# A change to a kernel

A Trainium2 kernel in raw Bass. Each change is traced through the code before it is run; then its result is given, and at the end why.

## The inputs

From the reference program:

~~~python
D_MODEL = 1024
BATCH = 1
SEQ = 512
DEPTH = 1
D_LRU = 1024
LRU_HEADS = 16
LRU_HEAD_DIM = D_LRU // LRU_HEADS
CONV_WIDTH = 4
LRU_C = 8.0
D_POOL = 512
POOL_WINDOWS = (2, 4, 8, 16)
POOL_GROUPS = len(POOL_WINDOWS)
POOL_GROUP_DIM = D_POOL // POOL_GROUPS
D_IN = 2 * D_LRU + D_POOL + 2 * D_MODEL
N_GROUPS = 4
EXPERTS_PER_GROUP = 8
N_EXPERTS = N_GROUPS * EXPERTS_PER_GROUP
TOP_K_EXPERT = 2
D_EXPERT = 512
EXPERT_BLOCK = 256
PLE_DIM = 256
EPS = 1e-6
kernel_name = "hybrid_rglru_pool_hmoe_ple"
_drawn_inputs = setup_inputs
def setup_inputs(seed: int = 0) -> dict:
    key = jax.random.key(seed)
    ks = jax.random.split(key, 32)
    L, D = DEPTH, D_MODEL
    nrm = lambda k, shape, scale: jax.random.normal(k, shape, jnp.float32) * scale
    a_lo, a_hi = 0.9 ** (1.0 / LRU_C), 0.999 ** (1.0 / LRU_C)
    a0 = jax.random.uniform(ks[9], (L, D_LRU), jnp.float32, a_lo, a_hi)
    return {
        "x": nrm(ks[0], (BATCH, SEQ, D), 1.0),
        "p": nrm(ks[1], (DEPTH, BATCH, SEQ, PLE_DIM), 1.0),
        "norm_mix_g": 1.0 + nrm(ks[2], (L, D), 0.05),
        "w_in": nrm(ks[3], (L, D, D_IN), D ** -0.5),
        "conv_w": nrm(ks[4], (L, CONV_WIDTH, D_LRU), CONV_WIDTH ** -0.5),
        "conv_b": nrm(ks[5], (L, D_LRU), 0.02),
        "w_rg": nrm(ks[6], (L, LRU_HEADS, LRU_HEAD_DIM, LRU_HEAD_DIM), LRU_HEAD_DIM ** -0.5),
        "b_rg": nrm(ks[7], (L, D_LRU), 0.02),
        "w_ig": nrm(ks[8], (L, LRU_HEADS, LRU_HEAD_DIM, LRU_HEAD_DIM), LRU_HEAD_DIM ** -0.5),
        "b_ig": nrm(ks[10], (L, D_LRU), 0.02),
        "lru_lambda": jnp.log(a0) - jnp.log1p(-a0),
        "w_pool": nrm(ks[11], (L, POOL_GROUPS, POOL_GROUP_DIM, POOL_GROUP_DIM), POOL_GROUP_DIM ** -0.5),
        "pool_scale": 1.0 + nrm(ks[12], (L, D_POOL), 0.05),
        "w_up_a": nrm(ks[13], (L, D_LRU, D), D_LRU ** -0.5),
        "w_up_b": nrm(ks[14], (L, D_POOL, D), D_POOL ** -0.5),
        "w_out": nrm(ks[15], (L, D, D), D ** -0.5),
        "norm_ffn_g": 1.0 + nrm(ks[16], (L, D), 0.05),
        "w_router_group": nrm(ks[17], (L, D, N_GROUPS), D ** -0.5),
        "b_router_group": nrm(ks[18], (L, N_GROUPS), 0.01),
        "w_router_expert": nrm(ks[19], (L, D, N_EXPERTS), D ** -0.5),
        "b_router_expert": nrm(ks[20], (L, N_EXPERTS), 0.01),
        "w_gate_e": nrm(ks[21], (L, N_EXPERTS, D, D_EXPERT), D ** -0.5),
        "w_up_e": nrm(ks[22], (L, N_EXPERTS, D, D_EXPERT), D ** -0.5),
        "w_down_e": nrm(ks[23], (L, N_EXPERTS, D_EXPERT, D), D_EXPERT ** -0.5),
        "norm_ple_g": 1.0 + nrm(ks[24], (L, D), 0.05),
        "w_ple": nrm(ks[25], (L, PLE_DIM, D), PLE_DIM ** -0.5),
        "w_ple_gate": nrm(ks[26], (L, D, D), D ** -0.5),
        "final_norm_g": 1.0 + nrm(ks[27], (D,), 0.05),
    }
def setup_inputs(seed=0):
    import zlib
    import numpy as np
    out = dict(_drawn_inputs(seed))
    spreads = {}
    factors = {'b_rg': 23.68,
     'b_ig': 17.827,
     'b_router_group': 3.137,
     'b_router_expert': 3.835,
     'norm_ple_g': 6.846}
    for name, (base, spread) in spreads.items():
        noise = np.random.default_rng([zlib.crc32(name.encode()), seed]).standard_normal(out[name].shape)
        drawn = base * np.exp(spread * noise) if base else spread * noise
        out[name] = __import__('jax').numpy.asarray(drawn.astype(out[name].dtype))
    for name, factor in factors.items():
        out[name] = (out[name] * factor).astype(out[name].dtype)
    return out
~~~

## The kernel

This version passes the check below. Parts that the changes do not touch are left out, as marked.

~~~python
from contextlib import ExitStack
import concourse.bass as bass
from concourse import mybir
ALU = mybir.AluOpType
ACT = mybir.ActivationFunctionType
AX = mybir.AxisListType
F32 = mybir.dt.float32
BF16 = mybir.dt.bfloat16
I32 = mybir.dt.int32
U32 = mybir.dt.uint32
P = 128
EPS = 1e-6
LRU_C = 8.0
WINDOWS = (2, 4, 8, 16)
GELU_CUBIC = 0.044715
GELU_SCALE = 1.5957691216057308
SLOTS = 8
SLOT = 4096
C = 64
UNROLL = 8
BIG = 1e30
def build(nc, x, p, norm_mix_g, w_in, conv_w, conv_b, w_rg, b_rg, w_ig, b_ig, lru_lambda, w_pool, pool_scale,
          w_up_a, w_up_b, w_out, norm_ffn_g, w_router_group, b_router_group, w_router_expert, b_router_expert,
          w_gate_e, w_up_e, w_down_e, norm_ple_g, w_ple, w_ple_gate, final_norm_g, out):
    _, S, D = x.shape
    TT = S // P
    KD = D // P
    NX = conv_w.shape[2] // P
    NB = w_up_b.shape[1] // P
    NG = b_router_group.shape[1]
    NE = b_router_expert.shape[1]
    PG = NE // NG
    FE = w_gate_e.shape[3]
    KF = FE // P
    KP = p.shape[3] // P
    NL = NG + NE
    HALF = D // 2
    FAR = 4096
    assert NE % UNROLL == 0 and (3 * UNROLL) % SLOTS == 0 and S == 512 and D == 1024
    E_XA, E_XB, E_YA = (0, 1), 2, (3, 4)
    E_MERGE = SLOTS
    E_OUT = E_MERGE + 8
    E_EXP = E_OUT + 2
    SCRATCH_SLOT = 5
    y_rows = nc.dram_tensor("expert_rows", [2 * S, D], F32, kind="Internal").ap()
    ctx = ExitStack()
    with ctx:
        def sb(name, shape, dt=F32):
            return ctx.enter_context(nc.sbuf_tensor(name, shape, dt))
        def sem(name):
            return ctx.enter_context(nc.semaphore(name))
# ... lines 52 to 54 left out
        r3 = sb("r3", [P, KD * S])
        r4 = sb("r4", [P, NB * S])
# ... lines 57 to 62 left out
        u2 = r2[:, :].rearrange("p (i d) -> p i d", i=TT)
# ... lines 64 to 75 left out
        PAD = WINDOWS[-1]
        W = PAD + S
# ... lines 78 to 82 left out
        assert o <= 3 * SLOT
        sg_a = junk[:, :].rearrange("p (b t) -> p b t", b=2)
        sg_b = gain[:, :].rearrange("p (b t) -> p b t", b=2)
        yrow = r4[:, :].rearrange("p (b d) -> p b d", b=2)
        xT = junk[:, :].rearrange("p (b k c) -> p b k c", b=2, k=KD)
        hT = r3[:, 0:2 * KF * C].rearrange("p (b k c) -> p b k c", b=2, k=KF)
        o = 2 * KF * C
        sig = r3[:, o:o + 2 * KF * C].rearrange("p (b k c) -> p b k c", b=2, k=KF)
        o += 2 * KF * C
        pick = r3[:, o:o + 2 * TT * C].rearrange("p (b i c) -> p b i c", b=2, i=TT)
        o += 2 * TT * C
        yT = r3[:, o:o + KD * C].rearrange("p (k c) -> p k c", k=KD)
        o += KD * C
        pinfo = r3[:, o:o + 2 * TT * 2].rearrange("p (b i c) -> p b i c", b=2, i=TT)
        vecs = sb("vecs", [P, P])
        NV = 8 * NX + NB
        prm = sb("prm", [P, NV])
# ... lines 100 to 104 left out
        ident = sb("ident", [P, P])
        before = sb("before", [P, P], BF16)
        ones = sb("ones", [P, P], BF16)
        iota = sb("iota", [P, C])
        token = sb("token", [P, TT])
# ... lines 110 to 122 left out
        oh2 = sb("oh2", [P, TT, NE])
        routed = sb("routed", [P, TT, NE])
        routed_bf = sb("routed_bf", [P, TT, NE], BF16)
        place = sb("place", [P, NE + 1, TT])
        info = sb("info", [P, NE + 1, TT, 2])
        rounds_i = sb("rounds_i", [P, 1], I32)
        row_i = sb("row_i", [P, 4], U32)
        gate_c = sb("gate_c", [P, 4])
        bank = [ctx.enter_context(nc.psum_tensor(f"bank{b}", [P, 512], F32)) for b in range(8)]
        x_in = [sem(f"x_in{i}") for i in range(TT)]
# ... lines 133 to 137 left out
        const_ready = sem("const_ready")
        pool_step = sem("pool_step")
# ... lines 140 to 181 left out
        rounds_ready = sem("rounds_ready")
        next_round = sem("next_round")
        pick_ready = sem("pick_ready")
        xT_psum = sem("xT_psum")
        xT_ready = sem("xT_ready")
        info_psum = sem("info_psum")
        info_ready = sem("info_ready")
        gate_psum = sem("gate_psum")
        gate_up_psum = sem("gate_up_psum")
        sig_ready = sem("sig_ready")
        gated = sem("gated")
        hidden_ready = sem("hidden_ready")
        yT_psum = sem("yT_psum")
        yT_ready = sem("yT_ready")
        y_psum = sem("y_psum")
        y_stored = sem("y_stored")
        rows_taken = sem("rows_taken")
        scattered = sem("scattered")
        row_free = sem("row_free")
# ... lines 201 to 210 left out
        def slots_at(n):
            return 16 * (n // SLOTS + (1 if n % SLOTS < SCRATCH_SLOT else 0))
# ... lines 213 to 215 left out
        NZ = len(ztiles)
        z_free = {"xa": conv_done, "xb": xb_copied, "ya": ya_used}
        def wslot(n, k):
            return ring[:, n % SLOTS, :].rearrange("p (k f) -> p k f", k=k)
        T_PLE = E_EXP
        T_PG = T_PLE + 1
# ... lines 222 to 233 left out
        def _(sp):
            for i in range(TT):
                sp.dma_start(xin[:, i, :], x[0, i * P:(i + 1) * P, :]).then_inc(x_in[i], 16)
            def entry(n, src, k):
                wait_read(n - SLOTS)
                dst = ring[:, n % SLOTS, 0:k * src.shape[2]].rearrange("p (k f) -> p k f", k=k)
                sp.dma_start(dst, src).then_inc(slot_full[n % SLOTS], 16)
            def wait_read(n):
                if 0 <= n < SCRATCH_SLOT:
                    sp.wait_ge(z_ready, 4 * (n + 1))
                elif E_MERGE <= n < E_OUT:
                    sp.wait_ge(merge_psum, 4 * ((n - E_MERGE) // 4 + 1))
                elif n >= E_OUT:
                    sp.wait_ge(out_psum, TT * (n - E_OUT + 1))
# ... lines 248 to 268 left out
            def load_expert(m, e):
                n, k, w = E_EXP + m, (KD, KD, KF)[m % 3], (w_gate_e, w_up_e, w_down_e)[m % 3]
                src = w[0, e].rearrange("(k p) n -> p k n", p=P) if isinstance(e, int) else \
                    w[0, bass.ds(e, 1)].rearrange("o (k p) n -> p (o k) n", p=P)
                sp.dma_start(wslot(n, k), src).then_inc(slot_full[n % SLOTS], 16)
# ... lines 274 to 279 left out
            with sp.Fori(0, rounds) as r:
                with sp.Fori(0, NE // UNROLL) as g:
                    it = sp.snap(r * (NE // UNROLL) + g)
                    n0 = sp.snap(it * UNROLL)
                    after_body = sp.snap((g * UNROLL + UNROLL) % NE)
                    def wait_expert_read(m):
                        q = m - SLOTS
                        sp.wait_ge((gate_psum, gate_up_psum, yT_psum)[q % 3], n0 + (q // 3 + 1))
                    for m in range(SLOTS, 3 * UNROLL):
                        wait_expert_read(m)
                        load_expert(m, g * UNROLL + m // 3)
# ... lines 291 to 312 left out
        def _(pool):
            steps = 0
            def after(ins):
                nonlocal steps
                steps += 1
                ins.then_inc(pool_step, 1)
                pool.wait_ge(pool_step, steps)
# ... lines 320 to 323 left out
            nc.gpsimd.affine_select(out=ident[:, :], in_=ident[:, :], compare_op=ALU.not_equal, fill=1.0, base=0,
                                    pattern=[[-1, P]], channel_multiplier=1).then_inc(const_ready, 1)
            nc.gpsimd.memset(diag[:, :, :, :], 0.0).then_inc(zero_ready, 1)
            nc.gpsimd.memset(eps[:, :], EPS).then_inc(const_ready, 1)
            nc.gpsimd.affine_select(out=before[:, :], in_=before[:, :], compare_op=ALU.is_gt, fill=0.0, base=0,
                                    pattern=[[1, P]], channel_multiplier=-1).then_inc(const_ready, 1)
            nc.gpsimd.memset(ones[:, :], 1.0).then_inc(const_ready, 1)
            nc.gpsimd.iota(iota[:, :], pattern=[[1, C]], base=0, channel_multiplier=0,
                           allow_small_or_imprecise_dtypes=True).then_inc(const_ready, 1)
            nc.gpsimd.iota(token[:, :], pattern=[[P, TT]], base=-FAR, channel_multiplier=1,
                           allow_small_or_imprecise_dtypes=True).then_inc(const_ready, 1)
            nc.gpsimd.memset(xbp[:, :, 0:PAD], 0.0).then_inc(pool_step, 1)
            nc.gpsimd.memset(wsum[:, :, 0:PAD], 0.0).then_inc(pool_step, 1)
            steps += 2
            pool.wait_ge(pool_step, steps)
            pool.wait_ge(prm_ready, 2)
            for g, w in enumerate(WINDOWS):
                pool.wait_ge(xb_copied, g + 1)
                src, b, s = xbp[:, g, :], 0, 1
                while s < w:
# ... lines 344 to 349 left out
                nc.gpsimd.tensor_tensor(xbp[:, g, PAD:W], dst[:, PAD:W], xbp[:, g, PAD:W],
                                        ALU.subtract).then_inc(pooled, 1)
                pool.wait_ge(pooled, g + 1)
            pool.wait_ge(rounds_ready, 1)
            rounds = pool.value_load(rounds_i[0:1, 0:1], min_val=1, max_val=S // C)
            pool.sem_inc(row_free, 2)
            last_row = pool.to_reg(2 * S - 1)
            with pool.Fori(0, rounds) as r:
                with pool.Fori(0, NE // UNROLL) as g:
                    n0 = pool.snap((r * (NE // UNROLL) + g) * UNROLL)
                    for m in range(UNROLL):
                        pool.wait_ge(y_stored, n0 * 2 + 2 * (m + 2))
                        pool.sem_inc(rows_taken, 1)
                        nc.gpsimd.indirect_dma_start(
                            out=y_rows[:, :], out_offset=bass.IndirectOffsetOnAxis(ap=row_i[0:C, m % 4:m % 4 + 1], axis=0),
                            in_=yrow[0:C, m % 2, :], in_offset=None, bounds_check=last_row,
                            oob_is_err=False).then_inc(scattered, 16)
                        pool.wait_ge(scattered, n0 * 16 + 16 * (m + 1))
                        pool.sem_inc(row_free, 1)
        @block.scalar
        def _(act):
            steps = 0
            def after(ins):
                nonlocal steps
                steps += 1
                ins.then_inc(act_chain, 1)
                act.wait_ge(act_chain, steps)
# ... lines 377 to 393 left out
            def norm(q, src):
                after(nc.scalar.activation(junk[:, :], src, ACT.Square, accum_out=ssq[:, q:q + 1]))
                nc.scalar.activation(std[:, q:q + 1], ssq[:, q:q + 1], ACT.Sqrt, bias=eps[:, 0:1],
                                     scale=1.0 / D).then_inc(std_done, 1)
            act.wait_ge(const_ready, 6)
            for i in range(TT):
                act.wait_ge(x_in[i], 16)
                norm(i, xin[:, i, :])
            def copy_transposed(q, dst, banks):
                i, h = q // 2, q % 2
                act.wait_ge(ut_psum, q + 1)
                dst_k = dst[:, 4 * h:4 * h + 4, (i % TT) * P:(i % TT + 1) * P]
                nc.scalar.activation(dst_k, bank[banks[q % 4]][:, :].rearrange("p (k t) -> p k t", k=4),
                                     ACT.Copy).then_inc(ut_ready, 1)
            for q in range(2 * TT):
                copy_transposed(q, uT, (4, 5, 6, 7))
# ... lines 410 to 412 left out
            def lru_gates(c):
                b = c % 2
                act.wait_ge(gates_psum, c + 1)
                if c >= 2:
                    act.wait_ge(scan_done, c - 1)
                after(nc.scalar.activation(lru_t[:, b, :], bank[4 + 2 * b][:, :], ACT.Sigmoid, bias=col(5, c)))
                nc.scalar.activation(lru_i[:, b, :], bank[5 + 2 * b][:, :], ACT.Sigmoid, bias=col(6, c)).then_inc(i_ready, 1)
                nc.scalar.activation(lru_t[:, b, :], lru_t[:, b, :], ACT.Tanh, scale=decay[:, c:c + 1]).then_inc(tanh_ready, 1)
                act.wait_ge(tanh_ready, c + 1)
                act.wait_ge(sqrt_free, c + 1)
                nc.scalar.activation(lru_t[:, b, :], lru_t[:, b, :], ACT.Sqrt, scale=-4.0).then_inc(sqrt_ready, 1)
            def pool_copy(g):
                t = NX + g
                act.wait_ge(z_ready, t + 1)
                nc.scalar.activation(xbp[:, g, PAD:W], bank[t % 4][:, :], ACT.Copy).then_inc(xb_copied, 1)
            def gelu(c):
                t = NX + NB + c
                b = c % 2
                act.wait_ge(z_ready, t + 1)
                if c >= 2:
                    act.wait_ge(ya_used, c - 1)
                nc.scalar.activation(gel[:, b, :], bank[t % 4][:, :], ACT.Square).then_inc(sq_ready, 1)
                act.wait_ge(garg_ready, c + 1)
                nc.scalar.activation(gel[:, b, :], gel[:, b, :], ACT.Sigmoid, scale=GELU_SCALE).then_inc(gsig_ready, 1)
            def pool_scaled(g):
                act.wait_ge(mixed, g + 1)
                nc.scalar.activation(hb[:, g, :], bank[4 + g][:, :], ACT.Copy,
                                     scale=prm[:, 8 * NX + g:8 * NX + g + 1]).then_inc(hb_ready, 1)
# ... lines 441 to 469 left out
            nc.scalar.activation(t4[:, 7, :], t4[:, 6, :], ACT.Exp).then_inc(eexp_ready, 1)
            act.wait_ge(rounds_ready, 1)
            rounds = act.value_load(rounds_i[0:1, 0:1], min_val=1, max_val=S // C)
            with act.Fori(0, rounds) as r:
                with act.Fori(0, NE // UNROLL) as g:
                    n0 = act.snap((r * (NE // UNROLL) + g) * UNROLL)
                    for m in range(UNROLL):
                        b = m % 2
                        act.wait_ge(gate_up_psum, n0 + (m + 1))
                        nc.scalar.activation(sig[:, b, :, :].rearrange("p k c -> p (k c)"), bank[2][:, 0:KF * C],
                                             ACT.Sigmoid).then_inc(sig_ready, 1)
                        act.wait_ge(yT_psum, n0 + (m + 1))
                        nc.scalar.activation(yT.rearrange("p k c -> p (k c)"), bank[4][:, 0:KD * C],
                                             ACT.Copy).then_inc(yT_ready, 1)
                        act.wait_ge(y_psum, n0 + (m + 1))
                        act.wait_ge(row_free, n0 + (m + 1))
                        nc.scalar.activation(yrow[0:C, b, 0:HALF], bank[5][0:C, :], ACT.Copy,
                                             scale=gate_c[0:C, m % 4:m % 4 + 1]).then_inc(y_stored, 1)
            for i in range(TT):
                for h in range(2):
                    q = 2 * i + h
                    act.wait_ge(ple_psum, q + 1)
                    nc.scalar.activation(ple[:, i, h * HALF:(h + 1) * HALF], bank[q % 4][:, :], ACT.Copy).then_inc(ple_ready, 1)
            act.dma_start(gain[:, :], norm_ple_g[0].partition_broadcast(P)).then_inc(gain_in, 16)
            for i in range(TT):
# ... lines 495 to 513 left out
        def _(dve):
            v = nc.vector
            steps = 0
            def after(ins):
                nonlocal steps
                steps += 1
                ins.then_inc(dve_chain, 1)
                dve.wait_ge(dve_chain, steps)
            def normalise(q, src, dst):
                dve.wait_ge(std_done, q + 1)
                after(v.reciprocal(rstd[:, q:q + 1], std[:, q:q + 1]))
                v.scalar_tensor_tensor(out=dst, in0=src, scalar=rstd[:, q:q + 1], in1=gain[:, :], op0=ALU.mult,
                                       op1=ALU.mult).then_inc(norm_done, 1)
            dve.wait_ge(gain_in, 16)
            for i in range(TT):
                normalise(i, xin[:, i, :], xin[:, i, :])
            dve.wait_ge(const_ready, 6)
            dve.wait_ge(vec_psum, 1)
            v.tensor_copy(prm[:, :], bank[0][:, 0:NV]).then_inc(prm_ready, 1)
            dve.wait_ge(prm_ready, 1)
# ... lines 534 to 551 left out
            def conv(c):
                z, y = bank[c % 4], xc[:, c % 2, :]
                dve.wait_ge(z_ready, c + 1)
                after(v.tensor_scalar(y, z[:, :], tap(3, c), col(4, c), ALU.mult, ALU.add))
                for d in (1, 2, 3):
                    ins = v.scalar_tensor_tensor(out=y[:, d:S], in0=z[:, 0:S - d], scalar=tap(3 - d, c), in1=y[:, d:S],
                                                 op0=ALU.mult, op1=ALU.add)
                    if d < 3:
                        after(ins)
                    else:
                        ins.then_inc(conv_done, 1)
# ... lines 563 to 575 left out
            def gelu(c):
                t, b = NX + NB + c, c % 2
                y, w = bank[t % 4], gel[:, b, :]
                dve.wait_ge(sq_ready, c + 1)
                after(v.tensor_scalar(w, w, GELU_CUBIC, 1.0, ALU.mult, ALU.add))
                v.tensor_tensor(w, w, y[:, :], ALU.mult).then_inc(garg_ready, 1)
                dve.wait_ge(gsig_ready, c + 1)
                v.tensor_tensor(w, w, y[:, :], ALU.mult).then_inc(ya_used, 1)
                dve.wait_ge(ya_used, c + 1)
                dve.wait_ge(scan_done, c + 1)
                v.tensor_tensor(ha[:, c, :], ha[:, c, :], w, ALU.mult).then_inc(ha_ready, 1)
# ... lines 587 to 616 left out
            def bc(ap, n):
                return ap.unsqueeze(2).to_broadcast([P, ap.shape[1], n])
            def first_max(scores, n, best, index, cands, onehot):
                after(v.tensor_reduce(best, scores, AX.X, ALU.max))
                after(v.tensor_tensor(cands, scores, bc(best, n), ALU.is_equal))
                after(v.scalar_tensor_tensor(out=cands, in0=cands, scalar=-float(C),
                                             in1=iota[:, 0:n].unsqueeze(1).to_broadcast([P, TT, n]),
                                             op0=ALU.mult, op1=ALU.add))
                after(v.tensor_reduce(index, cands, AX.X, ALU.min))
                after(v.tensor_tensor(onehot, cands, bc(index, n), ALU.is_equal))
# ... lines 627 to 654 left out
            after(v.tensor_tensor(cand[:, :, :], oh1[:, :, :], bc(t4[:, 10, :], NE), ALU.mult))
            after(v.tensor_tensor(el[:, :, :], oh2[:, :, :], bc(t4[:, 11, :], NE), ALU.mult))
            after(v.tensor_tensor(info_gate, cand[:, :, :], el[:, :, :], ALU.add))
            after(v.scalar_tensor_tensor(out=info_row, in0=oh2[:, :, :], scalar=float(S), in1=bc(token[:, :], NE),
                                         op0=ALU.mult, op1=ALU.add))
            after(v.tensor_copy(info[:, NE, :, :], info[:, 0, :, :]))
            dve.wait_ge(places_psum, 1)
# ... lines 662 to 667 left out
            def make_pick(b, e):
                where = place[:, e, :] if isinstance(e, int) else place[:, bass.ds(e, 1), :].rearrange("p o i -> p (o i)")
                v.tensor_tensor(pick[:, b, :, :], iota[:, :].unsqueeze(1).to_broadcast([P, TT, C]), bc(where, C),
                                ALU.is_equal).then_inc(pick_ready, 1)
            def make_info(b, e):
                src = info[:, e, :, :] if isinstance(e, int) else \
                    info[:, bass.ds(e, 1), :, :].rearrange("p o i c -> p (o i) c")
                v.tensor_copy(pinfo[:, b, :, :], src).then_inc(pick_ready, 1)
            def take_x(b):
                v.tensor_copy(xT[:, b, :, :].rearrange("p k c -> p (k c)"), bank[0][:, :]).then_inc(xT_ready, 1)
            def take_info(b4):
                v.tensor_scalar(row_i[0:C, b4:b4 + 1], bank[1][0:C, 0:1], float(FAR), None, ALU.add).then_inc(info_ready, 1)
                v.tensor_copy(gate_c[0:C, b4:b4 + 1], bank[1][0:C, 1:2]).then_inc(info_ready, 1)
            dve.wait_ge(rounds_ready, 1)
            make_pick(0, 0)
            make_info(0, 0)
            dve.wait_ge(xT_psum, 1)
            take_x(0)
            dve.wait_ge(info_psum, 1)
            take_info(0)
            dve.sem_inc(y_stored, 2)
            rounds = dve.value_load(rounds_i[0:1, 0:1], min_val=1, max_val=S // C)
            with dve.Fori(0, rounds) as r:
                with dve.Fori(0, NE // UNROLL) as g:
                    n0 = dve.snap((r * (NE // UNROLL) + g) * UNROLL)
                    for m in range(UNROLL):
                        b = m % 2
                        nxt = g * UNROLL + (m + 1)
                        make_pick(1 - b, nxt)
                        make_info(1 - b, nxt)
                        dve.wait_ge(sig_ready, n0 + (m + 1))
                        sg = sig[:, b, :, :].rearrange("p k c -> p (k c)")
                        v.tensor_tensor(sg, sg, bank[2][:, 0:KF * C], ALU.mult).then_inc(gated, 1)
                        dve.wait_ge(gated, n0 + (m + 1))
                        v.tensor_tensor(hT[:, b, :, :].rearrange("p k c -> p (k c)"), sg, bank[3][:, 0:KF * C],
                                        ALU.mult).then_inc(hidden_ready, 1)
                        dve.wait_ge(xT_psum, n0 + (m + 2))
                        take_x(1 - b)
                        dve.wait_ge(info_psum, n0 + (m + 2))
                        take_info((m + 1) % 4)
                        dve.wait_ge(y_psum, n0 + (m + 1))
                        dve.wait_ge(row_free, n0 + (m + 1))
                        v.tensor_scalar(yrow[0:C, b, HALF:D], bank[6][0:C, :], gate_c[0:C, m % 4:m % 4 + 1], None,
                                        ALU.mult).then_inc(y_stored, 1)
                dve.wait_ge(pick_ready, r * (2 * NE) + 2 * (NE + 1))
                v.tensor_scalar(place[:, :, :], place[:, :, :], -float(C), None, ALU.add).then_inc(next_round, 1)
                dve.wait_ge(next_round, r + 1)
            dve.wait_ge(pT_psum, 1)
# ... lines 716 to 737 left out
        def _(pe):
            def mm(*a, **k):
                return nc.tensor.matmul(*a, **k)
# ... lines 741 to 743 left out
            def transpose_rows(q, src, banks):
                i, h = q // 2, q % 2
                if h == 0:
                    pe.wait_ge(norm_done, i + 1)
                if q % (2 * TT) >= 4:
                    pe.wait_ge(ut_ready, q - 3)
                for k in range(4):
                    ins = nc.tensor.transpose(bank[banks[q % 4]][:, k * P:(k + 1) * P],
                                              src[:, i % TT, (4 * h + k) * P:(4 * h + k + 1) * P], ident[:, :])
                ins.then_inc(ut_psum, 1)
# ... lines 754 to 756 left out
            def lru_gates(c):
                pe.wait_ge(conv_done, c + 1)
                if c >= 2:
                    pe.wait_ge(i_ready, c - 1)
                if c == 0:
                    pe.wait_ge(lru_in, 16 * 9)
                for w in range(2):
                    ins = mm(bank[4 + 2 * (c % 2) + w][:, :], diag[:, c, w, :], xc[:, c % 2, :], start=True, stop=True)
                ins.then_inc(gates_psum, 1)
            def mix(g):
                pe.wait_ge(pooled, g + 1)
                if g == 0:
                    pe.wait_ge(i_ready, NX)
                mm(bank[4 + g][:, :], wpool[:, g, :], xbp[:, g, PAD:W], start=True, stop=True).then_inc(mixed, 1)
# ... lines 771 to 786 left out
            def product(out_, n, k_tiles, cols, rhs, done=None):
                w = wslot(n, KD) if k_tiles == KD else \
                    ring[:, n % SLOTS, 0:NB * HALF].rearrange("p (k f) -> p k f", k=NB)
                for k in range(k_tiles):
                    ins = mm(out_, w[:, k, cols], rhs[:, k, :], start=(k == 0), stop=(k == k_tiles - 1))
                return ins
# ... lines 793 to 827 left out
            def logits(i):
                pe.wait_ge(ut_ready, 2 * (TT + i + 1))
                for k in range(KD):
                    ins = mm(bank[4][:, i * 64:i * 64 + NL], u2T[:, k, i * P:(i + 1) * P], wrt[:, k, :],
                             start=(k == 0), stop=(k == KD - 1))
                return ins
# ... lines 834 to 837 left out
                    logits(i - 1)
            logits(TT - 1).then_inc(logits_psum, 1)
            pe.wait_ge(routed_ready, 1)
            pe.wait_ge(const_ready, 6)
            for i in range(TT):
                dst = bank[5][:, i * NE:(i + 1) * NE]
                mm(dst, before[:, :], routed_bf[:, i, :], start=True, stop=(i == 0))
                for j in range(i):
                    mm(dst, ones[:, :], routed_bf[:, j, :], start=False, stop=(j == i - 1))
            for i in range(TT):
                ins = mm(bank[5][:, TT * NE:(TT + 1) * NE], ones[:, :], routed_bf[:, i, :], start=(i == 0), stop=(i == TT - 1))
            ins.then_inc(places_psum, 1)
            def gather(b, tiles):
                for k in tiles:
                    for i in range(TT):
                        ins = mm(bank[0][:, k * C:(k + 1) * C], u2[:, i, k * P:(k + 1) * P], pick[:, b, i, :],
                                 start=(i == 0), stop=(i == TT - 1))
                return ins
            def gather_info(b):
                for i in range(TT):
                    ins = mm(bank[1][0:C, 0:2], pick[:, b, i, :], pinfo[:, b, i, :], start=(i == 0), stop=(i == TT - 1))
                ins.then_inc(info_psum, 1)
            pe.wait_ge(pick_ready, 2)
            gather(0, range(KD)).then_inc(xT_psum, 1)
            gather_info(0)
            rounds = pe.value_load(rounds_i[0:1, 0:1], min_val=1, max_val=S // C)
            with pe.Fori(0, rounds) as r:
                with pe.Fori(0, NE // UNROLL) as g:
                    it = pe.snap(r * (NE // UNROLL) + g)
                    n0 = pe.snap(it * UNROLL)
                    laps = pe.snap(it * (16 * 3 * UNROLL // SLOTS))
                    for m in range(UNROLL):
                        b = m % 2
                        pe.wait_ge(xT_ready, n0 + (m + 1))
                        for which in range(2):
                            n = E_EXP + 3 * m + which
                            pe.wait_ge(slot_full[n % SLOTS], laps + slots_at(n))
                            w = wslot(n, KD)
                            for f in range(KF):
                                for k in range(KD):
                                    ins = mm(bank[2 + which][:, f * C:(f + 1) * C], w[:, k, f * P:(f + 1) * P],
                                             xT[:, b, k, :], start=(k == 0), stop=(k == KD - 1))
                            ins.then_inc(gate_up_psum if which else gate_psum, 1)
                        pe.wait_ge(pick_ready, n0 * 2 + 2 * (m + 2))
                        gather(1 - b, range(6))
                        n = E_EXP + 3 * m + 2
                        pe.wait_ge(slot_full[n % SLOTS], laps + slots_at(n))
                        pe.wait_ge(hidden_ready, n0 + (m + 1))
                        w = wslot(n, KF)
                        for d in range(KD):
                            for k in range(KF):
                                ins = mm(bank[4][:, d * C:(d + 1) * C], w[:, k, d * P:(d + 1) * P], hT[:, b, k, :],
                                         start=(k == 0), stop=(k == KF - 1))
                        ins.then_inc(yT_psum, 1)
                        gather(1 - b, range(6, KD)).then_inc(xT_psum, 1)
                        pe.wait_ge(info_ready, n0 * 2 + 2 * (m + 1))
                        pe.wait_ge(y_stored, n0 * 2 + 2 * (m + 1))
                        pe.wait_ge(yT_ready, n0 + (m + 1))
                        gather_info(1 - b)
                        for d in range(KD):
                            ins = nc.tensor.transpose(bank[5 + d // 4][0:C, (d % 4) * P:(d % 4 + 1) * P], yT[:, d, :],
                                                      ident[:, :])
                        ins.then_inc(y_psum, 1)
            last = pe.snap(rounds * (16 * 3 * NE // SLOTS))
            pe.wait_ge(y_stored, rounds * (2 * NE) + 2)
            pe.wait_ge(info_ready, rounds * (2 * NE) + 2)
            pe.wait_ge(slot_full[s0], last + slots_at(T_PLE) + 16)
            for i in range(TT):
# ... lines 906 to 938 left out
_INS = ["x", "p", "norm_mix_g", "w_in", "conv_w", "conv_b", "w_rg", "b_rg", "w_ig", "b_ig", "lru_lambda", "w_pool",
        "pool_scale", "w_up_a", "w_up_b", "w_out", "norm_ffn_g", "w_router_group", "b_router_group", "w_router_expert",
        "b_router_expert", "w_gate_e", "w_up_e", "w_down_e", "norm_ple_g", "w_ple", "w_ple_gate", "final_norm_g"]
_OUTS = [((1, 512, 1024), "float32")]
def kernel(**inputs):
# ... lines 944 to 949 left out
    for name in _INS:
        a = _np.ascontiguousarray(inputs[name])
        arrays[f"in_{name}_dram"] = a
        args.append(nc.dram_tensor(f"in_{name}_dram", a.shape, _mybir.dt.from_np(a.dtype), kind="ExternalInput").ap())
    for i, (shape, dtype) in enumerate(_OUTS):
        dt = _mybir.dt.from_np(_np.dtype(dtype))
        args.append(nc.dram_tensor(f"out_{i}_dram", shape, dt, kind="ExternalOutput").ap())
# ... lines 957 to 961 left out
~~~

## The check

Each version is built for the chip and then run in the instruction-level simulator with its race detector on. The run must end, and the outputs must be finite and agree with the reference within bounds. A version can fail by a data race, a semaphore race, a deadlock, NaN or inf, wrong values, a read of memory that it has not written, or a refusal by the build. The simulator fills memory that was never written with NaN and refuses most reads of bytes that still belong to an earlier tile.

## Change 1, to the kernel above

~~~diff
--- before.py
+++ after.py
@@ -43,6 +43,7 @@
     E_EXP = E_OUT + 2
     SCRATCH_SLOT = 5
     y_rows = nc.dram_tensor("expert_rows", [2 * S, D], F32, kind="Internal").ap()
+    y_halves = y_rows.rearrange("r (h d) -> (r h) d", h=2)
     ctx = ExitStack()
     with ctx:
         def sb(name, shape, dt=F32):
@@ -83,17 +84,19 @@
         assert o <= 3 * SLOT
         sg_a = junk[:, :].rearrange("p (b t) -> p b t", b=2)
         sg_b = gain[:, :].rearrange("p (b t) -> p b t", b=2)
-        yrow = r4[:, :].rearrange("p (b d) -> p b d", b=2)
+        yrow = r4[:, 0:2 * HALF].rearrange("p (b d) -> p b d", b=2)
+        xrow = r4[:, 2 * HALF:3 * HALF]
         xT = junk[:, :].rearrange("p (b k c) -> p b k c", b=2, k=KD)
-        hT = r3[:, 0:2 * KF * C].rearrange("p (b k c) -> p b k c", b=2, k=KF)
-        o = 2 * KF * C
-        sig = r3[:, o:o + 2 * KF * C].rearrange("p (b k c) -> p b k c", b=2, k=KF)
-        o += 2 * KF * C
-        pick = r3[:, o:o + 2 * TT * C].rearrange("p (b i c) -> p b i c", b=2, i=TT)
-        o += 2 * TT * C
-        yT = r3[:, o:o + KD * C].rearrange("p (k c) -> p k c", k=KD)
-        o += KD * C
-        pinfo = r3[:, o:o + 2 * TT * 2].rearrange("p (b i c) -> p b i c", b=2, i=TT)
+        o = 0
+        def r3_part(n):
+            nonlocal o
+            o += n
+            return r3[:, o - n:o]
+        hT = r3_part(KF * C).rearrange("p (k c) -> p k c", k=KF)
+        sig = r3_part(FE // 2)
+        hid = r3_part(FE // 2)
+        pick = r3_part(2 * TT * C).rearrange("p (b i c) -> p b i c", b=2, i=TT)
+        pinfo = r3_part(2 * TT * 2).rearrange("p (b i c) -> p b i c", b=2, i=TT)
         vecs = sb("vecs", [P, P])
         NV = 8 * NX + NB
         prm = sb("prm", [P, NV])
@@ -126,6 +129,7 @@
         place = sb("place", [P, NE + 1, TT])
         info = sb("info", [P, NE + 1, TT, 2])
         rounds_i = sb("rounds_i", [P, 1], I32)
+        row_base = sb("row_base", [P, 1])
         row_i = sb("row_i", [P, 4], U32)
         gate_c = sb("gate_c", [P, 4])
         bank = [ctx.enter_context(nc.psum_tensor(f"bank{b}", [P, 512], F32)) for b in range(8)]
@@ -182,6 +186,8 @@
         rounds_ready = sem("rounds_ready")
         next_round = sem("next_round")
         pick_ready = sem("pick_ready")
+        xrow_psum = sem("xrow_psum")
+        xrow_ready = sem("xrow_ready")
         xT_psum = sem("xT_psum")
         xT_ready = sem("xT_ready")
         info_psum = sem("info_psum")
@@ -191,8 +197,8 @@
         sig_ready = sem("sig_ready")
         gated = sem("gated")
         hidden_ready = sem("hidden_ready")
-        yT_psum = sem("yT_psum")
-        yT_ready = sem("yT_ready")
+        hT_psum = sem("hT_psum")
+        hT_ready = sem("hT_ready")
         y_psum = sem("y_psum")
         y_stored = sem("y_stored")
         rows_taken = sem("rows_taken")
@@ -284,7 +290,7 @@
                     after_body = sp.snap((g * UNROLL + UNROLL) % NE)
                     def wait_expert_read(m):
                         q = m - SLOTS
-                        sp.wait_ge((gate_psum, gate_up_psum, yT_psum)[q % 3], n0 + (q // 3 + 1))
+                        sp.wait_ge((gate_psum, gate_up_psum, y_psum)[q % 3], n0 + (q // 3 + 1))
                     for m in range(SLOTS, 3 * UNROLL):
                         wait_expert_read(m)
                         load_expert(m, g * UNROLL + m // 3)
@@ -330,8 +336,12 @@
             nc.gpsimd.memset(ones[:, :], 1.0).then_inc(const_ready, 1)
             nc.gpsimd.iota(iota[:, :], pattern=[[1, C]], base=0, channel_multiplier=0,
                            allow_small_or_imprecise_dtypes=True).then_inc(const_ready, 1)
-            nc.gpsimd.iota(token[:, :], pattern=[[P, TT]], base=-FAR, channel_multiplier=1,
+            nc.gpsimd.iota(token[:, :], pattern=[[2 * P, TT]], base=-FAR, channel_multiplier=2,
                            allow_small_or_imprecise_dtypes=True).then_inc(const_ready, 1)
+            nc.gpsimd.memset(row_base[0:C, :], float(FAR)).then_inc(const_ready, 1)
+            pool.wait_ge(const_ready, 7)
+            nc.gpsimd.memset(row_base[C:P, :], float(FAR + 1)).then_inc(const_ready, 1)
+            pool.wait_ge(const_ready, 8)
             nc.gpsimd.memset(xbp[:, :, 0:PAD], 0.0).then_inc(pool_step, 1)
             nc.gpsimd.memset(wsum[:, :, 0:PAD], 0.0).then_inc(pool_step, 1)
             steps += 2
@@ -353,16 +363,16 @@
             pool.wait_ge(rounds_ready, 1)
             rounds = pool.value_load(rounds_i[0:1, 0:1], min_val=1, max_val=S // C)
             pool.sem_inc(row_free, 2)
-            last_row = pool.to_reg(2 * S - 1)
+            last_row = pool.to_reg(4 * S - 1)
             with pool.Fori(0, rounds) as r:
                 with pool.Fori(0, NE // UNROLL) as g:
                     n0 = pool.snap((r * (NE // UNROLL) + g) * UNROLL)
                     for m in range(UNROLL):
-                        pool.wait_ge(y_stored, n0 * 2 + 2 * (m + 2))
+                        pool.wait_ge(y_stored, n0 + (m + 2))
                         pool.sem_inc(rows_taken, 1)
                         nc.gpsimd.indirect_dma_start(
-                            out=y_rows[:, :], out_offset=bass.IndirectOffsetOnAxis(ap=row_i[0:C, m % 4:m % 4 + 1], axis=0),
-                            in_=yrow[0:C, m % 2, :], in_offset=None, bounds_check=last_row,
+                            out=y_halves, out_offset=bass.IndirectOffsetOnAxis(ap=row_i[:, m % 4:m % 4 + 1], axis=0),
+                            in_=yrow[:, m % 2, :], in_offset=None, bounds_check=last_row,
                             oob_is_err=False).then_inc(scattered, 16)
                         pool.wait_ge(scattered, n0 * 16 + 16 * (m + 1))
                         pool.sem_inc(row_free, 1)
@@ -395,7 +405,7 @@
                 after(nc.scalar.activation(junk[:, :], src, ACT.Square, accum_out=ssq[:, q:q + 1]))
                 nc.scalar.activation(std[:, q:q + 1], ssq[:, q:q + 1], ACT.Sqrt, bias=eps[:, 0:1],
                                      scale=1.0 / D).then_inc(std_done, 1)
-            act.wait_ge(const_ready, 6)
+            act.wait_ge(const_ready, 8)
             for i in range(TT):
                 act.wait_ge(x_in[i], 16)
                 norm(i, xin[:, i, :])
@@ -470,21 +480,24 @@
             nc.scalar.activation(t4[:, 7, :], t4[:, 6, :], ACT.Exp).then_inc(eexp_ready, 1)
             act.wait_ge(rounds_ready, 1)
             rounds = act.value_load(rounds_i[0:1, 0:1], min_val=1, max_val=S // C)
+            def copy_rows(n):
+                act.wait_ge(xrow_psum, n)
+                nc.scalar.activation(xrow, bank[0][:, :], ACT.Copy).then_inc(xrow_ready, 1)
+            def copy_xT(b, n):
+                act.wait_ge(xT_psum, n)
+                nc.scalar.activation(xT[:, b, :, :].rearrange("p (h j) c -> p j h c", h=2),
+                                     bank[4][:, :].rearrange("p (j h c) -> p j h c", j=4, h=2), ACT.Copy).then_inc(xT_ready, 1)
+            copy_rows(1)
+            copy_xT(0, 1)
             with act.Fori(0, rounds) as r:
                 with act.Fori(0, NE // UNROLL) as g:
                     n0 = act.snap((r * (NE // UNROLL) + g) * UNROLL)
                     for m in range(UNROLL):
                         b = m % 2
                         act.wait_ge(gate_up_psum, n0 + (m + 1))
-                        nc.scalar.activation(sig[:, b, :, :].rearrange("p k c -> p (k c)"), bank[2][:, 0:KF * C],
-                                             ACT.Sigmoid).then_inc(sig_ready, 1)
-                        act.wait_ge(yT_psum, n0 + (m + 1))
-                        nc.scalar.activation(yT.rearrange("p k c -> p (k c)"), bank[4][:, 0:KD * C],
-                                             ACT.Copy).then_inc(yT_ready, 1)
-                        act.wait_ge(y_psum, n0 + (m + 1))
-                        act.wait_ge(row_free, n0 + (m + 1))
-                        nc.scalar.activation(yrow[0:C, b, 0:HALF], bank[5][0:C, :], ACT.Copy,
-                                             scale=gate_c[0:C, m % 4:m % 4 + 1]).then_inc(y_stored, 1)
+                        nc.scalar.activation(sig, bank[2][:, 0:FE // 2], ACT.Sigmoid).then_inc(sig_ready, 1)
+                        copy_rows(n0 + (m + 2))
+                        copy_xT(1 - b, n0 + (m + 2))
             for i in range(TT):
                 for h in range(2):
                     q = 2 * i + h
@@ -527,7 +540,7 @@
             dve.wait_ge(gain_in, 16)
             for i in range(TT):
                 normalise(i, xin[:, i, :], xin[:, i, :])
-            dve.wait_ge(const_ready, 6)
+            dve.wait_ge(const_ready, 8)
             dve.wait_ge(vec_psum, 1)
             v.tensor_copy(prm[:, :], bank[0][:, 0:NV]).then_inc(prm_ready, 1)
             dve.wait_ge(prm_ready, 1)
@@ -655,7 +668,7 @@
             after(v.tensor_tensor(cand[:, :, :], oh1[:, :, :], bc(t4[:, 10, :], NE), ALU.mult))
             after(v.tensor_tensor(el[:, :, :], oh2[:, :, :], bc(t4[:, 11, :], NE), ALU.mult))
             after(v.tensor_tensor(info_gate, cand[:, :, :], el[:, :, :], ALU.add))
-            after(v.scalar_tensor_tensor(out=info_row, in0=oh2[:, :, :], scalar=float(S), in1=bc(token[:, :], NE),
+            after(v.scalar_tensor_tensor(out=info_row, in0=oh2[:, :, :], scalar=2.0 * S, in1=bc(token[:, :], NE),
                                          op0=ALU.mult, op1=ALU.add))
             after(v.tensor_copy(info[:, NE, :, :], info[:, 0, :, :]))
             dve.wait_ge(places_psum, 1)
@@ -673,19 +686,15 @@
                 src = info[:, e, :, :] if isinstance(e, int) else \
                     info[:, bass.ds(e, 1), :, :].rearrange("p o i c -> p (o i) c")
                 v.tensor_copy(pinfo[:, b, :, :], src).then_inc(pick_ready, 1)
-            def take_x(b):
-                v.tensor_copy(xT[:, b, :, :].rearrange("p k c -> p (k c)"), bank[0][:, :]).then_inc(xT_ready, 1)
             def take_info(b4):
-                v.tensor_scalar(row_i[0:C, b4:b4 + 1], bank[1][0:C, 0:1], float(FAR), None, ALU.add).then_inc(info_ready, 1)
-                v.tensor_copy(gate_c[0:C, b4:b4 + 1], bank[1][0:C, 1:2]).then_inc(info_ready, 1)
+                v.tensor_scalar(row_i[:, b4:b4 + 1], bank[1][:, 0:1], row_base[:, 0:1], None, ALU.add).then_inc(info_ready, 1)
+                v.tensor_copy(gate_c[:, b4:b4 + 1], bank[1][:, 1:2]).then_inc(info_ready, 1)
             dve.wait_ge(rounds_ready, 1)
             make_pick(0, 0)
             make_info(0, 0)
-            dve.wait_ge(xT_psum, 1)
-            take_x(0)
             dve.wait_ge(info_psum, 1)
             take_info(0)
-            dve.sem_inc(y_stored, 2)
+            dve.sem_inc(y_stored, 1)
             rounds = dve.value_load(rounds_i[0:1, 0:1], min_val=1, max_val=S // C)
             with dve.Fori(0, rounds) as r:
                 with dve.Fori(0, NE // UNROLL) as g:
@@ -696,18 +705,17 @@
                         make_pick(1 - b, nxt)
                         make_info(1 - b, nxt)
                         dve.wait_ge(sig_ready, n0 + (m + 1))
-                        sg = sig[:, b, :, :].rearrange("p k c -> p (k c)")
-                        v.tensor_tensor(sg, sg, bank[2][:, 0:KF * C], ALU.mult).then_inc(gated, 1)
+                        v.tensor_tensor(hid, sig, bank[2][:, 0:FE // 2], ALU.mult).then_inc(gated, 1)
                         dve.wait_ge(gated, n0 + (m + 1))
-                        v.tensor_tensor(hT[:, b, :, :].rearrange("p k c -> p (k c)"), sg, bank[3][:, 0:KF * C],
-                                        ALU.mult).then_inc(hidden_ready, 1)
-                        dve.wait_ge(xT_psum, n0 + (m + 2))
-                        take_x(1 - b)
+                        v.tensor_tensor(hid, hid, bank[2][:, FE // 2:FE], ALU.mult).then_inc(hidden_ready, 1)
+                        dve.wait_ge(hT_psum, n0 + (m + 1))
+                        v.tensor_copy(hT.rearrange("p (h j) c -> p j h c", h=2),
+                                      bank[3][:, 0:FE // 2].rearrange("p (j h c) -> p j h c", j=2, h=2)).then_inc(hT_ready, 1)
                         dve.wait_ge(info_psum, n0 + (m + 2))
                         take_info((m + 1) % 4)
                         dve.wait_ge(y_psum, n0 + (m + 1))
                         dve.wait_ge(row_free, n0 + (m + 1))
-                        v.tensor_scalar(yrow[0:C, b, HALF:D], bank[6][0:C, :], gate_c[0:C, m % 4:m % 4 + 1], None,
+                        v.tensor_scalar(yrow[:, b, :], bank[5][:, :], gate_c[:, m % 4:m % 4 + 1], None,
                                         ALU.mult).then_inc(y_stored, 1)
                 dve.wait_ge(pick_ready, r * (2 * NE) + 2 * (NE + 1))
                 v.tensor_scalar(place[:, :, :], place[:, :, :], -float(C), None, ALU.add).then_inc(next_round, 1)
@@ -838,7 +846,7 @@
                     logits(i - 1)
             logits(TT - 1).then_inc(logits_psum, 1)
             pe.wait_ge(routed_ready, 1)
-            pe.wait_ge(const_ready, 6)
+            pe.wait_ge(const_ready, 8)
             for i in range(TT):
                 dst = bank[5][:, i * NE:(i + 1) * NE]
                 mm(dst, before[:, :], routed_bf[:, i, :], start=True, stop=(i == 0))
@@ -847,19 +855,27 @@
             for i in range(TT):
                 ins = mm(bank[5][:, TT * NE:(TT + 1) * NE], ones[:, :], routed_bf[:, i, :], start=(i == 0), stop=(i == TT - 1))
             ins.then_inc(places_psum, 1)
-            def gather(b, tiles):
-                for k in tiles:
-                    for i in range(TT):
-                        ins = mm(bank[0][:, k * C:(k + 1) * C], u2[:, i, k * P:(k + 1) * P], pick[:, b, i, :],
+            def gather(b):
+                for i in range(TT):
+                    for h in range(2):
+                        ins = mm(bank[0][h * C:(h + 1) * C, :], pick[:, b, i, :], u2[:, i, h * HALF:(h + 1) * HALF],
                                  start=(i == 0), stop=(i == TT - 1))
-                return ins
+                ins.then_inc(xrow_psum, 1)
             def gather_info(b):
                 for i in range(TT):
-                    ins = mm(bank[1][0:C, 0:2], pick[:, b, i, :], pinfo[:, b, i, :], start=(i == 0), stop=(i == TT - 1))
+                    for h in range(2):
+                        ins = mm(bank[1][h * C:(h + 1) * C, 0:2], pick[:, b, i, :], pinfo[:, b, i, :],
+                                 start=(i == 0), stop=(i == TT - 1))
                 ins.then_inc(info_psum, 1)
+            def transpose_x():
+                for j in range(4):
+                    ins = nc.tensor.transpose(bank[4][:, j * P:(j + 1) * P], xrow[:, j * P:(j + 1) * P], ident[:, :])
+                ins.then_inc(xT_psum, 1)
             pe.wait_ge(pick_ready, 2)
-            gather(0, range(KD)).then_inc(xT_psum, 1)
+            gather(0)
             gather_info(0)
+            pe.wait_ge(xrow_ready, 1)
+            transpose_x()
             rounds = pe.value_load(rounds_i[0:1, 0:1], min_val=1, max_val=S // C)
             with pe.Fori(0, rounds) as r:
                 with pe.Fori(0, NE // UNROLL) as g:
@@ -873,33 +889,35 @@
                             n = E_EXP + 3 * m + which
                             pe.wait_ge(slot_full[n % SLOTS], laps + slots_at(n))
                             w = wslot(n, KD)
-                            for f in range(KF):
-                                for k in range(KD):
-                                    ins = mm(bank[2 + which][:, f * C:(f + 1) * C], w[:, k, f * P:(f + 1) * P],
-                                             xT[:, b, k, :], start=(k == 0), stop=(k == KD - 1))
+                            for k in range(KD):
+                                for h in range(2):
+                                    ins = mm(bank[2][h * C:(h + 1) * C, which * (FE // 2):(which + 1) * (FE // 2)],
+                                             xT[:, b, k, :], w[:, k, h * (FE // 2):(h + 1) * (FE // 2)],
+                                             start=(k == 0), stop=(k == KD - 1))
                             ins.then_inc(gate_up_psum if which else gate_psum, 1)
                         pe.wait_ge(pick_ready, n0 * 2 + 2 * (m + 2))
-                        gather(1 - b, range(6))
+                        gather(1 - b)
+                        pe.wait_ge(hidden_ready, n0 + (m + 1))
+                        for j in range(2):
+                            ins = nc.tensor.transpose(bank[3][:, j * P:(j + 1) * P], hid[:, j * P:(j + 1) * P], ident[:, :])
+                        ins.then_inc(hT_psum, 1)
+                        pe.wait_ge(info_ready, n0 * 2 + 2 * (m + 1))
+                        gather_info(1 - b)
+                        pe.wait_ge(xrow_ready, n0 + (m + 2))
+                        transpose_x()
                         n = E_EXP + 3 * m + 2
                         pe.wait_ge(slot_full[n % SLOTS], laps + slots_at(n))
-                        pe.wait_ge(hidden_ready, n0 + (m + 1))
+                        pe.wait_ge(y_stored, n0 + (m + 1))
+                        pe.wait_ge(hT_ready, n0 + (m + 1))
                         w = wslot(n, KF)
-                        for d in range(KD):
-                            for k in range(KF):
-                                ins = mm(bank[4][:, d * C:(d + 1) * C], w[:, k, d * P:(d + 1) * P], hT[:, b, k, :],
+                        for k in range(KF):
+                            for h in range(2):
+                                ins = mm(bank[5][h * C:(h + 1) * C, :], hT[:, k, :], w[:, k, h * HALF:(h + 1) * HALF],
                                          start=(k == 0), stop=(k == KF - 1))
-                        ins.then_inc(yT_psum, 1)
-                        gather(1 - b, range(6, KD)).then_inc(xT_psum, 1)
-                        pe.wait_ge(info_ready, n0 * 2 + 2 * (m + 1))
-                        pe.wait_ge(y_stored, n0 * 2 + 2 * (m + 1))
-                        pe.wait_ge(yT_ready, n0 + (m + 1))
-                        gather_info(1 - b)
-                        for d in range(KD):
-                            ins = nc.tensor.transpose(bank[5 + d // 4][0:C, (d % 4) * P:(d % 4 + 1) * P], yT[:, d, :],
-                                                      ident[:, :])
                         ins.then_inc(y_psum, 1)
             last = pe.snap(rounds * (16 * 3 * NE // SLOTS))
-            pe.wait_ge(y_stored, rounds * (2 * NE) + 2)
+            pe.wait_ge(y_stored, rounds * NE + 1)
+            pe.wait_ge(xT_ready, rounds * NE + 1)
             pe.wait_ge(info_ready, rounds * (2 * NE) + 2)
             pe.wait_ge(slot_full[s0], last + slots_at(T_PLE) + 16)
             for i in range(TT):
~~~

### Trace

1. Hunks in order.
- `y_halves`: `y_rows` viewed as [2048, 512].
- `yrow` becomes [128, 2, 512], `xrow` is `r4[:, 1024:1536]`. `hT`, `sig` and `hid` are single buffers in `r3`; `yT` goes.
- New `row_base`; semaphores `xrow_psum`, `xrow_ready`, `hT_psum`, `hT_ready` replace `yT_*`.
- SP: the down slot waits on `y_psum`.
- Pool: `token` steps by 2; two `row_base` memsets; `const_ready` ends at 8.
- Pool scatter: 128 partitions, `y_stored >= n0+m+2`, bound 2047.
- ACT: `const_ready` 8; `copy_rows` (bank 0), `copy_xT` (bank 4); Sigmoid of `bank[2][:, 0:256]`.
- DVE: `const_ready` 8; scalar `2.0 * S`; `take_info` on 128 partitions; seed 1; `hid`, `hT` (bank 3), `yrow` (bank 5).
- PE: two-half `gather`, `gather_info`, `transpose_x`; gate and up both in bank 2; down in bank 5; tail waits.

2. Sizes. `r3` takes 256·3 + 512 + 16 = 1296 of 4096 columns, `r4` 1536 of 2048. Semaphores grow by two net. Each new matmul writes 64 partitions from 0 or 64 and at most 512 columns. Each DVE instruction has at most one PSUM input.

3. `const_ready`. Six Pool increments precede the first memset, which makes 7. `pool.wait_ge(const_ready, 7)` needs all seven and comes before the eighth is issued. The printed consumers wait for 8, the final value. Lines 741 to 743, PE's opening, are left out and untouched by the diff.

4. Accumulation flags. Do two groups open in one bank clear each other? The Trainium skill, page "PSUM — Partial Sum Buffer", states that a first matmul clears the bits of the bank only on the quadrants it writes, and that groups in different quadrants are independent. h=0 writes quadrants 0–1, h=1 quadrants 2–3, in banks 0, 1, 2 and 5. In bank 2 the up group starts at k=0 after the gate group ended at k=7; bits clear, data stays. That page also says matmuls complete in program order.

5. Layouts. `bank[0][h*64+c, f]` = x[c, 512h+f]. Transpose j gives `bank[4][p, 128j+64h+c]` = x[c, 512h+128j+p], k-tile 4h+j, which is `"p (h j) c"`. `hid[h*64+c, f]` is hidden column 256h+f; transpose j gives tile 2h+j, matching `hT`'s `(h j)` with j=2. Both agree with the weights' `(k p)`.

6. Row indices. `token` = 256i+2p−4096 = 2t−4096; a second choice adds 1024; `row_base` adds 4096 or 4097. Token 0, first choice: 0 and 1. Token 511, second choice: 2046 and 2047, inside `last_row`. An empty place gives 4096 or 4097, beyond the bound, with `oob_is_err=False`. Half-row 2(t+512)+h is row t+512, half h, the layout `y_rows` had before.

7. Counts, with N = n0+m from 0 to 32·rounds−1. `y_stored` starts at 1 and trip N raises it to N+2. Pool waits N+2: 2 at N=0, 15 at N=13. PE's down waits N+1: the seed at N=0, DVE's read of bank 5 from trip N−1 afterwards. The tail `rounds*NE+1` is 33 for one round, the value after N=31. `xT_ready` is 1 after the prologue and N+2 after trip N, so its tail value is also 33.

8. Deadlock, trip 0. PE gate/up needs `xT_ready` 1 (prologue). `gather` needs `pick_ready` 4, which DVE raises first in its trip. Sigmoid needs `gate_up_psum` 1, `copy_rows` `xrow_psum` 2, `hid` `sig_ready` 1. PE then raises `hT_psum` 1 and `info_psum` 2 without needing anything later from DVE. `transpose_x` needs `xrow_ready` 2, down needs `hT_ready` 1. Every wait has its producer upstream; trips 13 and 31 shift all values alike.

9. Bank 2, read against write. Sigmoid waits `gate_up_psum`, so both groups are complete. DVE reads after `sig_ready`, so ACT and DVE do not overlap there. Trip N+1's gate writes follow `pe.wait_ge(hidden_ready, n0 + (m + 1))`, and that increment follows the `gated` wait.

10. Single buffers.
- `sig`: Sigmoid N+1 waits `gate_up_psum` N+2, behind PE's `hidden_ready` N+1 wait, behind DVE's read.
- `hid`: DVE rewrites it after its own `hT_psum` wait, which the transposes raise.
- `hT`: DVE's copy in N+1 comes after `dve.wait_ge(y_psum, N+1)` in trip N, when down has read it.
- Bank 3: the transposes of N+1 follow `pe.wait_ge(hT_ready, N+1)`.

11. Bank 0, `xrow`, bank 4, `xT`. `gather` in trip N follows the `xrow_ready` N+1 wait of trip N−1 or the prologue. `copy_rows` N+2 overwrites `xrow`; ACT has already waited `xT_psum` N+1 in the previous `copy_xT`, which the reading transposes raise. `transpose_x` in trip N rewrites bank 4 after `pe.wait_ge(xT_ready, N+1)` at the trip's top. `copy_xT(1-b)` waits `xT_psum` N+2, raised by matmuls behind those of trip N−1 that read that half.

12. Prologue use of bank 4 and `xrow`. Bank 4 held the logits. `transpose_x` follows `pick_ready` 2, and `make_pick(0, 0)` follows DVE's self-waited `after` chain and `rounds_ready`; the lines reading the logits are left out. `xrow` lies in `r4`, first written after `xrow_psum` 1, behind all earlier PE work; `r4`'s earlier view is left out. ACT's Sigmoid read of bank 2 and its copies touch disjoint memory, so neighbours on that queue do not conflict.

13. Bank 1, `pick`, `pinfo`. `gather_info` N waits `info_ready` 2N+2, both reads of the previous `take_info`. `make_pick` in trip N+1 overwrites the half that PE read in trip N−1; DVE waited `info_psum` N+2 in trip N, raised after those reads.

14. `gate_c` read. The scale is read by DVE from a column DVE wrote one trip earlier. Is there a chain? `take_info` raises `info_ready` to 2N+2, PE waits that before down N, and DVE waits `y_psum` N+1.

15. `row_i` read by the scatter. The same chain continues through `y_stored` N+2. Column reuse: trip N+3 writes column N%4; DVE waited `row_free` N+3 in trip N+2, which with the seed 2 means scatter N has landed. `yrow[:, b]` in trip N waits `row_free` N+1, scatter N−2 complete. Consecutive scatters are separated by the `scattered` wait.

16. Ring slots. Down reads its slot until `y_psum` rises on the last matmul, and SP waits `y_psum` at `q // 3 + 1`. Lines 291 to 312 are left out; the diff changes nothing there.

17. Removed blocks. ACT's `y_psum` and `row_free` waits guarded its read of bank 5 and its write of `yrow`, both now DVE's. DVE's `xT_psum` wait guarded bank 0 and `xT`, now ACT's. The tail PE work gains `xT_ready`, covering the last reads of banks 0 and 4; `y_stored` covers banks 2, 3 and 5, `info_ready` bank 1.

18. Weighing. No printed line leads to a fault. The riskiest new accesses are the interleaved groups in bank 2, closed by `h * C` placing them on separate quadrants and by the `hidden_ready` wait, and the reuse of bank 4, closed by the `xT_ready` wait. The remaining risk sits in left-out lines. The version should pass.

Verdict before the run: it passes the check (chance of passing: 77 in 100).

### Result

The version passed the check.

## Why change 1 passed

A near version failed with a data race:

~~~text
RaceCondition: Serialization hazard (Pool instruction with Q7 core 0 writing SBUF partitions 64-79 then Pool instruction with Q7 core 4 writing SBUF partitions 64-79): the earlier instruction is Pool instruction #16 and engine Pool is only synchronized with Pool instructions through #15 when the current instruction issues; two Q7 cores both reading, or both writing, the same 16 SBUF partitions at the same time can corrupt data and hang the Pool engine (seen on trn2 hardware). Make the Pool engine wait for the earlier instruction's completion before it issues the current one.
Earlier instruction:
[cut]
~~~

From that version to this one:

~~~diff
--- before.py
+++ after.py
@@ -342,4 +342,5 @@
             pool.wait_ge(const_ready, 7)
             nc.gpsimd.memset(row_base[C:P, :], float(FAR + 1)).then_inc(const_ready, 1)
+            pool.wait_ge(const_ready, 8)
             nc.gpsimd.memset(xbp[:, :, 0:PAD], 0.0).then_inc(pool_step, 1)
             nc.gpsimd.memset(wsum[:, :, 0:PAD], 0.0).then_inc(pool_step, 1)
~~~

The tightest place was the Pool queue around the new `row_base` memsets. The rule comes from the near version's message: two Q7 cores both writing the same 16 SBUF partitions at once can corrupt data and hang Pool, so Pool must wait for the earlier instruction to complete.

Cores are counted from the operand's start partition. `nc.gpsimd.memset(row_base[C:P, :], float(FAR + 1))` starts at 64, so core 0 writes partitions 64-79. The next instruction, `nc.gpsimd.memset(xbp[:, :, 0:PAD], 0.0)`, starts at 0, so core 4 writes 64-79. These match the message's cores and partitions; it also has Pool synchronized through #15 and the earlier instruction at #16, which fits the start-64 memset, the first instruction after `pool.wait_ge(const_ready, 7)`. The tensors differ, yet the hazard stands.

`pool.wait_ge(const_ready, 8)` closes it. Six earlier increments plus two memsets make 8, reached only when the start-64 memset completes. The near version lacks this line alone. `pool.wait_ge(const_ready, 7)` likely guards the other side in the same way, since earlier start-0 instructions also put core 4 on 64-79 (its removal not run). The Trainium skill, page "GPSIMD Engine Reference", states that consecutive Pool instructions are no barrier between cores.

The simulator pass settles nothing about the chip.

The trace in hindsight. The pass was reached without the deciding cause: step 3 counted `const_ready` to 8 and explained the wait for 7, but never examined `pool.wait_ge(const_ready, 8)` or the core shift of the start-64 memset; step 18 named banks 2 and 4 as riskiest. Steps 4 to 15 closed the other risks.

Step 8 holds: `hT_psum` 1 follows `pe.wait_ge(hidden_ready, n0 + (m + 1))`, which DVE's second `hid` write raises before DVE waits for `hT_psum`, so no cycle results.

Steps 3, 12 and 16 rested on left-out lines; the run settles those doubts for the simulator's checks.

To carry over. When a change adds a Pool compute instruction whose operand starts at a partition other than 0, count the Q7 cores from that start and check for a completion wait between it and neighbouring Pool instructions that write the same 16 partitions from another core, even in different tensors.
